# A change to a kernel

A Trainium2 kernel in raw Bass. Each change is traced through the code before it is run; then its result is given, and at the end why.

## The inputs

From the reference program:

~~~python
D_MODEL = 1024
BATCH = 1
SEQ = 1024
DEPTH = 2
DEC_BATCH = 8
DEC_SEQ = 16
PAST_LEN = 256
CHUNK = 64
N_A_LAYERS = DEPTH // 2
N_B_LAYERS = DEPTH - N_A_LAYERS
EPS = 1e-6
GLA_HEADS = 4
GLA_DK = D_MODEL // 2 // GLA_HEADS
GLA_DV = D_MODEL // GLA_HEADS
GLA_GATE_RANK = 16
GLA_TAU = 16.0
GLA_BLOCK = 64
GLA_IN = 2 * GLA_HEADS * GLA_DK + 2 * GLA_HEADS * GLA_DV + GLA_GATE_RANK
ATT_HEADS = 16
ATT_DH = D_MODEL // ATT_HEADS
N_PAST_CHUNKS = 8
BAND_PAST = N_PAST_CHUNKS * CHUNK
BAND = BAND_PAST + CHUNK
REL_CLIP = 128
NEG_INF = -1e30
D_FF = -(-8 * D_MODEL // (3 * 256)) * 256
kernel_name = "yoco_gla_chunkband_stream_step"
_drawn_inputs = setup_inputs
def setup_inputs(seed: int = 0) -> dict:
    key = jax.random.key(seed)
    ks = jax.random.split(key, 24)
    f32 = jnp.float32
    win = min(BAND_PAST, PAST_LEN)
    nrm = lambda k, shape, s: jax.random.normal(k, shape, f32) * s
    return {
        "x_prompt": nrm(ks[0], (BATCH, SEQ, D_MODEL), 1.0),
        "x_sample": nrm(ks[1], (DEC_BATCH, DEC_SEQ, D_MODEL), 1.0),
        "state_gla": nrm(ks[2], (N_A_LAYERS, DEC_BATCH, GLA_HEADS, GLA_DK, GLA_DV), 1.0),
        "cache_k": nrm(ks[3], (DEC_BATCH, win, ATT_HEADS, ATT_DH), 1.0),
        "cache_v": nrm(ks[4], (DEC_BATCH, win, ATT_HEADS, ATT_DH), 1.0),
        "norm_mix": 1.0 + nrm(ks[5], (DEPTH, D_MODEL), 0.02),
        "norm_ffn": 1.0 + nrm(ks[6], (DEPTH, D_MODEL), 0.02),
        "norm_final": 1.0 + nrm(ks[7], (D_MODEL,), 0.02),
        "gla_w_in": nrm(ks[8], (N_A_LAYERS, D_MODEL, GLA_IN), D_MODEL ** -0.5),
        "gla_w_gate2": nrm(ks[9], (N_A_LAYERS, GLA_GATE_RANK, GLA_HEADS * GLA_DK), GLA_GATE_RANK ** -0.5),
        "gla_b_gate": nrm(ks[10], (N_A_LAYERS, GLA_HEADS * GLA_DK), 0.1),
        "gla_norm": 1.0 + nrm(ks[11], (N_A_LAYERS, GLA_HEADS * GLA_DV), 0.02),
        "gla_w_out": nrm(ks[12], (N_A_LAYERS, GLA_HEADS * GLA_DV, D_MODEL), (GLA_HEADS * GLA_DV) ** -0.5),
        "kv_norm": 1.0 + nrm(ks[13], (D_MODEL,), 0.02),
        "w_kv": nrm(ks[14], (D_MODEL, 2 * ATT_HEADS * ATT_DH), D_MODEL ** -0.5),
        "attn_w_q": nrm(ks[15], (N_B_LAYERS, D_MODEL, ATT_HEADS * ATT_DH), D_MODEL ** -0.5),
        "attn_rel_bias": nrm(ks[16], (N_B_LAYERS, ATT_HEADS, 2 * REL_CLIP + 1), 0.5),
        "attn_w_out": nrm(ks[17], (N_B_LAYERS, ATT_HEADS * ATT_DH, D_MODEL), (ATT_HEADS * ATT_DH) ** -0.5),
        "ffn_w_gate": nrm(ks[18], (DEPTH, D_MODEL, D_FF), D_MODEL ** -0.5),
        "ffn_w_up": nrm(ks[19], (DEPTH, D_MODEL, D_FF), D_MODEL ** -0.5),
        "ffn_w_down": nrm(ks[20], (DEPTH, D_FF, D_MODEL), D_FF ** -0.5),
    }
def setup_inputs(seed=0):
    import zlib
    import numpy as np
    out = dict(_drawn_inputs(seed))
    spreads = {}
    factors = {'norm_ffn': 2.968, 'norm_final': 8.212, 'gla_norm': 4.575, 'kv_norm': 7.534}
    for name, (base, spread) in spreads.items():
        noise = np.random.default_rng([zlib.crc32(name.encode()), seed]).standard_normal(out[name].shape)
        drawn = base * np.exp(spread * noise) if base else spread * noise
        out[name] = __import__('jax').numpy.asarray(drawn.astype(out[name].dtype))
    for name, factor in factors.items():
        out[name] = (out[name] * factor).astype(out[name].dtype)
    return out
~~~

## The kernel

This version passes the check below. Parts that the changes do not touch are left out, as marked.

~~~python
from contextlib import ExitStack, contextmanager
import concourse.bass as bass
from concourse import mybir
F32 = mybir.dt.float32
F32R = mybir.dt.float32r
I32 = mybir.dt.int32
ALU = mybir.AluOpType
ACT = mybir.ActivationFunctionType
P = 128
D = 1024
DK = D // P
SEQ = 1024
DEC_B, DEC_S = 8, 16
DEC = DEC_B * DEC_S
TOK = SEQ + DEC
NT = TOK // P
GRP = 384
# ... lines 18 to 23 stand in the diff
PAIRS = HEADS // 2
PAST = 256
CHUNK = 64
# ... lines 27 to 32 left out
HALF = TOK // 2
GS, AHEAD = 3, 2
O_PARTS = [(h, slice(c * (DK // 2), (c + 1) * (DK // 2)), slice(g * (HALF // 2), (g + 1) * (HALF // 2)))
# ... lines 36 to 39 left out
def operands(nc, S, ctx, tag):
    S.x_hi = ctx.enter_context(nc.sbuf_tensor(f"{tag}_x_hi", [P, DK, TOK], F32R))
    S.x_lo = ctx.enter_context(nc.sbuf_tensor(f"{tag}_x_lo", [P, DK, TOK], F32R))
def f32(ap):
    return ap.bitcast(F32)
@contextmanager
def semaphores(nc):
    made = []
    def sem(name):
        made.append(nc.alloc_semaphore(name))
        return made[-1]
    yield sem
# ... lines 52 to 57 left out
def begin(nc, S, a):
    with semaphores(nc) as sem:
        made, strip_in, strip_made, strip_kept = (
            sem(n) for n in ("consts_made", "strip_in", "strip_made", "strip_kept"))
        x_in = [sem(f"x_in{i}") for i in range(NT)]
# ... lines 63 to 68 stand in the diff
            strip = ctx.enter_context(nc.sbuf_tensor("bias_strip", [HEADS, STRIP], F32))
            xt = ctx.enter_context(nc.sbuf_tensor("x_rows", [P, NT, D], F32))
            ps = ctx.enter_context(nc.psum_tensor("x_ps", [P, 2, D], F32))
            block = ctx.enter_context(nc.Block())
            rows = [a["x_prompt"][0, i * P:(i + 1) * P, :] for i in range(NT - 1)]
# ... lines 74 to 80 stand in the diff
                    sp.dma_start(xt[:, i, :], rows[i]).then_inc(x_in[i], 16)
                    if i == 0:
                        sp.dma_start(S.gains[:, G_MIX0, :], a["norm_mix"][0].rearrange("(k p) -> p k", p=P),
                                     allow_slow_non_contiguous=True).then_inc(gain_in, 16)
                        sp.dma_start(table[:], a["attn_rel_bias"][0]).then_inc(strip_in, 16)
                    if i == 3:
                        sp.dma_start(a_raw.rearrange("p (k n) -> p k n", n=RANK), w_in[:, :, GLA_IN - RANK:]).then_inc(a_in, 16)
# ... lines 88 to 101 left out
            def _(act):
                act.wait_ge(gain_in, 16)
                for t in range(2):
                    act.wait_ge(taken, NG * (t + 1))
                    for k in range(DK):
                        cols = slice(t * GRP, (t + 1) * GRP)
                        m = act.activation(S.mix_x_hi[:, k, cols], S.res[:, k, cols], ACT.Copy,
                                           scale=S.gains[:, G_MIX0, k:k + 1])
# ... lines 110 to 116 stand in the diff
                for i in range(NT):
                    dve.wait_ge(turned, i + 1)
                    dve.tensor_copy(S.res[:, :, i * P:(i + 1) * P],
                                    ps[:, i % 2, :].rearrange("p (k t) -> p k t", t=P)).then_inc(taken, 1)
                    if i == 1:
                        dve.wait_ge(strip_in, 16)
                        dve.tensor_scalar(strip[:, STRIP_C:], table[:, ::-1], -1.0, None, ALU.mult).then_inc(strip_made, 1)
                        dve.tensor_scalar(strip[:, :STRIP_C], table[:, 2 * CLIP:].to_broadcast([HEADS, STRIP_C]), -1.0,
                                          None, ALU.mult).then_inc(strip_made, 1)
            @block.gpsimd
            def _(pool):
# ... lines 128 to 153 left out
                step(pool.memset(S.stream[:], 1.0))
                step(pool.affine_select(S.stream[:], S.stream[:], [[-DEC_S, DEC_B]], ALU.is_ge, 0.0, base=0,
# ... lines 156 to 163 stand in the diff
    def __init__(self, nc, S, sem, ctx, tag, gain, sums, spread, final=False, acc=None):
        self.S, self.gain, self.sums, self.spread, self.final = S, gain, sums, spread, final
        self.squared, self.paired, self.added = sem(f"{tag}_squared"), sem(f"{tag}_paired"), sem(f"{tag}_added")
        self.summed, self.rooted, self.inverse = sem(f"{tag}_summed"), sem(f"{tag}_rooted"), sem(f"{tag}_inverse")
        self.diagonal, self.spread_out = sem(f"{tag}_diagonal"), sem(f"{tag}_spread")
        self.normed, self.rounded = sem(f"{tag}_normed"), sem(f"{tag}_rounded")
        self.low = [sem(f"{tag}_low{i}") for i in range(2)]
        self.work = ctx.enter_context(nc.sbuf_tensor(f"{tag}_work", [P, self.BUFS, GRP], F32))
        self.acc = ctx.enter_context(nc.sbuf_tensor(f"{tag}_acc", [P, NG, GRP], F32)) if acc is None else acc
        self.rms = ctx.enter_context(nc.sbuf_tensor(f"{tag}_rms", [P, NT], F32))
    def chunk(self, tensor, c):
        t, k = divmod(c, DK)
        return tensor[:, k, t * GRP:(t + 1) * GRP]
# ... lines 177 to 182 left out
    def squares(self, act):
        for q in range(NG * DK // 2):
# ... lines 185 to 187 left out
            act.activation(self.work[:, q % 2 * 2:q % 2 * 2 + 2, :], self.S.res[:, 2 * i:2 * i + 2, t * GRP:(t + 1) * GRP],
                           ACT.Square).then_inc(self.squared, 1)
    def root(self, act):
        act.wait_ge(self.summed, NG)
        act.activation(self.rms[:], self.sums[:, :NT], ACT.Sqrt, bias=self.S.eps[:], scale=1.0 / D).then_inc(self.rooted, 1)
    def round(self, act):
        for c in range(NG * DK):
            act.wait_ge(self.normed, c + 1)
            act.copy(self.chunk(self.S.x_hi, c), self.work[:, c % self.BUFS, :]).then_inc(self.rounded, 1)
# ... lines 197 to 199 left out
    def sum_all(self, pe):
        for t in range(NG):
            pe.wait_ge(self.added, (t + 1) * DK // 2)
            for i in range(NG):
                tile = t * NG + i
                m = pe.matmul(self.sums[:, tile:tile + 1], self.acc[:, t, i * P:(i + 1) * P], self.S.ones[:, :1])
            m.then_inc(self.summed, 1)
    def spread_all(self, pe):
        for t in range(NG):
            pe.wait_ge(self.diagonal, t + 1)
            pe.matmul(self.spread[t], self.S.ones[:], self.acc[:, t, :]).then_inc(self.spread_out, 1)
# ... lines 211 to 213 left out
    def statistics(self, dve):
        for q in range(NG * DK // 2):
            t, i = divmod(q, DK // 2)
            a, b = self.work[:, q % 2 * 2, :], self.work[:, q % 2 * 2 + 1, :]
            dve.wait_ge(self.squared, q + 1)
            if i == 0:
                dve.tensor_tensor(self.acc[:, t, :], a, b, ALU.add).then_inc(self.added, 1)
# ... lines 221 to 224 left out
            dve.tensor_tensor(self.acc[:, t, :], self.acc[:, t, :], a, ALU.add).then_inc(self.added, 1)
# ... lines 226 to 228 left out
        for t in range(NG):
            dve.tensor_tensor(self.acc[:, t, :].rearrange("p (i c) -> p i c", c=P),
                              self.S.ident[:].unsqueeze(1).to_broadcast([P, NG, P]),
                              self.rms[:, t * NG:(t + 1) * NG].unsqueeze(2).to_broadcast([P, NG, P]),
                              ALU.mult).then_inc(self.diagonal, 1)
    def normalise(self, dve):
        for c in range(NG * DK + 2):
            if c < NG * DK:
# ... lines 237 to 239 left out
                if not self.final and c >= self.BUFS:
                    by, done = self.splitter(c - self.BUFS)
                    dve.wait_ge(self.low[by], done + 1)
                x = self.chunk(self.S.res, c)
                out = x if self.final else self.work[:, c % self.BUFS, :]
                if self.gain is None:
                    dve.tensor_tensor(out, x, self.spread[t], ALU.mult).then_inc(self.normed, 1)
                else:
                    dve.scalar_tensor_tensor(out, x, self.S.gains[:, self.gain, k:k + 1], self.spread[t], ALU.mult,
                                             ALU.mult).then_inc(self.normed, 1)
            if c >= 2 and not self.final and self.splitter(c - 2)[0] == 0:
                self.split(dve, c - 2)
    def split(self, engine, c):
        engine.wait_ge(self.rounded, c + 1)
        engine.tensor_tensor(self.chunk(self.S.x_lo, c), self.work[:, c % self.BUFS, :], f32(self.chunk(self.S.x_hi, c)),
                             ALU.subtract).then_inc(self.low[self.splitter(c)[0]], 1)
# ... lines 256 to 259 left out
    def ready(self, pe, t):
# ... lines 261 to 263 left out
        for by in range(2):
            pe.wait_ge(self.low[by], sum(self.splitter(c)[0] == by for c in range((t + 1) * DK)))
class LateNorm(Norm):
    def __init__(self, nc, S, sem, ctx, tag, gain, sums, spread, acc=None):
        super().__init__(nc, S, sem, ctx, tag, gain, sums, [spread[t % len(spread)] for t in range(NG)], acc=acc)
        self.places = len(spread)
        self.kept = sem(f"{tag}_kept")
# ... lines 271 to 282 left out
    def split(self, dve, t):
        for c in range(t * DK, (t + 1) * DK):
# ... lines 285 to 291 left out
            m.then_inc(self.low[0], 1)
    def keep(self, act):
        for t in range(NG):
            act.wait_ge(self.spread_out, t + 1)
            act.copy(self.work[:, t, :], self.spread[t]).then_inc(self.kept, 1)
    def spread_all(self, pe):
        for t in range(NG):
# ... lines 299 to 301 left out
            pe.matmul(self.spread[t], self.S.ones[:], self.acc[:, t, :]).then_inc(self.spread_out, 1)
    def ready(self, pe, t):
        pe.wait_ge(self.low[0], (t + 1) * DK)
class FirstNorm(LateNorm):
    def split(self, dve, t):
        for c in range(t * DK, (t + 1) * DK):
# ... lines 308 to 311 left out
            dve.scalar_tensor_tensor(lo, x, self.S.gains[:, self.gain, k:k + 1], f32(hi), ALU.mult, ALU.subtract
                                     ).then_inc(self.low[0], 1)
    def ready(self, pe, t, k=DK - 1):
        pe.wait_ge(self.low[0], t * DK + k + 1)
class PreparedNorm(LateNorm):
    def round_last(self, act):
        for t in range(NG):
            c = t * DK + DK - 1
            act.copy(self.chunk(self.S.x_hi, c), self.chunk(self.S.res, c)).then_inc(self.rounded, 1)
    def square_last(self, act, place):
        act.activation(place, self.S.res[:, DK - 1, :], ACT.Square).then_inc(self.squared, 1)
    def split(self, dve, t):
        for c in range(t * DK, (t + 1) * DK):
# ... lines 325 to 327 left out
            dve.tensor_tensor(lo, x, f32(hi), ALU.subtract).then_inc(self.low[0], 1)
    def gather_last(self, dve, place):
        total = self.acc[:].rearrange("p t g -> p (t g)")
        dve.wait_ge(self.squared, 1)
        dve.tensor_tensor(total, total, place, ALU.add).then_inc(self.added, 1)
# ... lines 333 to 338 left out
    def invert(self, dve):
# ... lines 340 to 342 left out
        for t in range(NG):
            dve.tensor_tensor(self.acc[:, t, :].rearrange("p (i c) -> p i c", c=P),
                              self.S.ident[:].unsqueeze(1).to_broadcast([P, NG, P]),
                              self.rms[:, t * NG:(t + 1) * NG].unsqueeze(2).to_broadcast([P, NG, P]),
                              ALU.mult).then_inc(self.diagonal, 1)
    def ready(self, pe, t, k):
        pe.wait_ge(self.low[0], t * DK + k + 1)
def keep_strips(sp, S, quarter):
    h = slice(quarter * HEADS // 4, (quarter + 1) * HEADS // 4)
    sp.dma_start(S.strips[h], S.strip_rows[h].unsqueeze(1).to_broadcast([HEADS // 4, P, STRIP])).then_inc(S.strips_kept, 16)
# ... lines 353 to 360 left out
def fetch_out_operands(sp, dst, S, n):
    h, k, cols = O_PARTS[n]
    return sp.dma_start(dst[h][:, k, cols], S.o_rows.rearrange("(k p) t -> p k t", p=P)[
        :, k, h * HALF + cols.start:h * HALF + cols.stop])
def ffn(nc, S, tag, w_out, gain, w_gate, w_up, w_down, y_rows=None, first_weights=(), under_way=()):
    NB = 288
# ... lines 367 to 381 left out
    TOKEN_PARTS = [slice(0, 512), slice(512, 1024), slice(1024, TOK)] if y_rows else THIRDS
# ... lines 383 to 399 left out
    SEQ = [(i, n, b) for i in range(FT) for n, b in schedule(i)] + DOWN
# ... lines 401 to 424 left out
    with semaphores(nc) as sem:
        def s(name):
            return sem(f"{tag}_{name}")
# ... lines 428 to 454 left out
        with ExitStack() as ctx:
            x_sum = S.ahead
            x_lo = ctx.enter_context(nc.sbuf_tensor(f"{tag}_x_lo", [P, 2, 7, KH, NB], F32R))
            with nc.sbuf_tensor(f"{tag}_w_whole", [P, R_OUT, 512], F32) as w_sum:
# ... lines 459 to 493 left out
            def bank(*x):
                if len(x) == 2:
                    cols = tokens_of(*x)
# ... lines 497 to 734 left out
            def _(pe):
# ... lines 736 to 751 left out
                def sum_out(n):
# ... lines 753 to 761 left out
                    cols = slice(g * NB, (g + 1) * NB)
# ... lines 763 to 850 left out
            def _(act):
# ... lines 852 to 882 left out
                def round_o(n):
                    h, k, cols = O_PARTS[n]
# ... lines 885 to 1007 left out
                def y_scale(t, m):
                    act.wait_ge(added, ADDED[len(UNITS) - DK + m, t])
                    x = S.res[:, m, TOKEN_PARTS[t]]
                    width = TOKEN_PARTS[t].stop - TOKEN_PARTS[t].start
# ... lines 1012 to 1046 left out
            def _(dve):
# ... lines 1048 to 1055 left out
                def difference(b, o, x, y, after=None):
                    if after:
                        dve.wait_ge(x_made, STEPS[b, after])
                    dve.tensor_tensor(x_place(2, b, o), x_place(2, b, x), x_place(2, b, y), ALU.subtract).then_inc(x_made, 1)
                def low(b, o):
                    dve.wait_ge(x_rounded, ROUNDS[b, o])
                    dve.wait_ge(x_made, STEPS[b, READ_BY[o]])
                    dve.tensor_tensor(x_place(1, b, o), x_place(2, b, o), f32(x_place(0, b, o)),
                                      ALU.subtract).then_inc(x_made, 1)
# ... lines 1065 to 1112 left out
                def hidden(i, b, h):
# ... lines 1114 to 1116 left out
                    dve.tensor_tensor(g, g, sets[b][:, P1 if h else U, :], ALU.mult).then_inc(hid_done[b], 1)
                def low_o(n):
                    h, k, cols = O_PARTS[n]
                    dve.wait_ge(o_rounded, n + 1)
                    dve.tensor_tensor(o_lo[h][:, k, cols], o_raw[h][:, k, cols], f32(o_hi[h][:, k, cols]),
                                      ALU.subtract).then_inc(o_low, 1)
# ... lines 1123 to 1223 left out
                def y_gather(t, m):
# ... lines 1225 to 1228 left out
                    width = TOKEN_PARTS[t].stop - TOKEN_PARTS[t].start
                    dve.wait_ge(y_gathered, t * DK + m)
                    total = y_sums[t % 2][:, :width]
                    dve.tensor_tensor(total, total, y_squares[m % 2][:, :width], ALU.add).then_inc(y_gathered, 1)
# ... lines 1233 to 1236 left out
                def y_take(i):
# ... lines 1238 to 1242 left out
                    dve.tensor_scalar(yt[i % 3], y_turn[1], y_rms[:, i:i + 1], None, ALU.mult).then_inc(y_taken[1], 1)
# ... lines 1244 to 1264 left out
def mixer(nc, S, a, tag):
# ... lines 1266 to 1268 left out
    VW = GLA_DV
    VT = VW // P
    BLK = GLA_BLOCK
    NB = SEQ // BLK
# ... lines 1273 to 1305 left out
        kind, h, _ = x
# ... lines 1307 to 1338 left out
    with semaphores(nc) as sem:
        def s_(name):
            return sem(f"{tag}_{name}")
        spilled, small_in, gains_in = s_("res_kept"), s_("small_in"), s_("gains_in")
        loaded = [s_(f"w_loaded{i}") for i in range(ST)]
        w_rounded, w_split = s_("w_rounded"), s_("w_split")
        filled = s_("sums_filled")
        done = {"a": s_("a_done"), "k": s_("kq_done"), "v": s_("v_done"), "g": s_("g_done")}
        done["q"] = done["k"]
        turn_filled = s_("turn_filled")
        taken = [s_(f"turn_taken{i}") for i in range(2)]
        softplus, decay, grown, scaled, lasts = (s_(n) for n in ("softplus", "decay", "grown", "scaled", "lasts"))
# ... lines 1351 to 1356 stand in the diff
        rooted, inverse, gated = s_("rooted"), s_("inverse"), s_("gated")
        m_ready = s_("mixed_ready")
        m_sent, st_in, st_out = S.mixed_sent, s_("state_in"), S.states_out
        with ExitStack() as ctx:
            def sb(name, shape, dt=F32):
                return ctx.enter_context(nc.sbuf_tensor(f"{tag}_{name}", shape, dt))
            def pb(name, shape):
                return ctx.enter_context(nc.psum_tensor(f"{tag}_{name}", shape, F32))
            sb("front", [P, 2 * DK * TOK + 6 * D])
            S.x_hi, S.x_lo, stage, w_hi, w_lo = S.mix_x_hi, S.mix_x_lo, S.mix_stage, S.mix_w_hi, S.mix_w_lo
            wv_hi, wv_lo = sb("wv_hi", [P, 2, D], F32R), sb("wv_lo", [P, 2, D], F32R)
            flat = S.res[:].rearrange("p k t -> p (k t)")
            v = flat[:, :2 * TOK].rearrange("p (i d) -> p i d", d=VW)
            gate = flat[:, 2 * TOK:4 * TOK].rearrange("p (i d) -> p i d", d=VW)
# ... lines 1371 to 1378 stand in the diff
            soft, least, ln, b_sum = (sb(n, [P, GRP]) for n in ("soft", "least", "ln", "b"))
            eb = sb("eb", [P, 2, GRP])
            last = sb("eb_last", [P, 2, NB + DEC_B])
# ... lines 1382 to 1387 left out
            st = sb("state", [P, STATES, VW])
            st_fin = sb("state_last", [P, VW])
            sc = sb("scores", [P, 3, P])
# ... lines 1391 to 1396 stand in the diff
            ups = pb("update_ps", [P, 2, 512])
            tps = pb("turn_ps", [P, 2, 512])
            stream_banks = (sps[:], ops[:], ups[:, 0, :], ups[:, 1, :])
            norm = FirstNorm(nc, S, sem, ctx, f"{tag}_norm", G_MIX0, tps[:, 0, :], [tps[:, 1, :GRP]], acc)
# ... lines 1401 to 1404 left out
            def width(x):
                return VW if x[0] in "vg" else GRP
# ... lines 1407 to 1413 stand in the diff
                engine.wait_ge(taken[FILL[x] % 2], FILL[x] // 2 + 1)
            def weights(x):
# ... lines 1416 to 1422 stand in the diff
                return stage[:, UNIT[x] % ST, :DK * RANK if x[0] == "a" else D]
            def block_tokens(i):
# ... lines 1425 to 1430 left out
            def _(sp):
                fetched = [MADE]
                def fetch(x):
# ... lines 1434 to 1439 left out
                    if kind in "vg":
                        col = 2 * NQK + (NV if kind == "g" else 0) + h * VW
                        src = w_in[:, 4 * half:4 * half + 4, col:col + VW]
                    elif kind == "a":
                        src = w_in[:, :, GLA_IN - RANK:]
                    else:
                        col = (NQK if kind == "k" else 0) + h * P
# ... lines 1447 to 1456 left out
                def send_streams(h, part):
                    sp.wait_ge(stepped, h * (NB + DEC_B) + NB + part.stop)
                    sp.dma_start(a["state_gla_sample"][0, part, h, :, :].rearrange("b k v -> k b v"), st_s[:, part]
# ... lines 1460 to 1466 stand in the diff
                             ).then_inc(small_in, 16)
                sp.dma_start(S.res_rows, S.res[:]).then_inc(spilled, 16)
# ... lines 1469 to 1510 left out
            def _(pool):
                def split_unit_(x):
# ... lines 1513 to 1515 left out
                    pool.tensor_tensor(lo, staged(x), f32(hi), ALU.subtract).then_inc(w_split, 1)
                def make_k2(n):
                    h, i = at_slot(n)
                    t = i // NG
                    pool.wait_ge(done["k"], COUNT["k", h, t])
# ... lines 1521 to 1524 left out
                    pool.tensor_tensor(k2[:, n % 2, :].rearrange("p (n t) -> p n t", t=length),
                                       kq[:, 0, i * P:(i + 1) * P].rearrange("p (n t) -> p n t", t=length),
                                       last[:, h % 2, first:first + blocks].unsqueeze(2).to_broadcast([P, blocks, length]),
                                       ALU.mult).then_inc(k2_made, 1)
                def spread_queries(h):
                    pool.wait_ge(done["k"], COUNT["q", h, NG - 1])
# ... lines 1531 to 1537 left out
                def spread_values(h):
                    pool.wait_ge(done["v"], COUNT["v", h, SAMPLE])
                    if h:
                        pool.wait_ge(u_filled, h * NT)
# ... lines 1542 to 1547 stand in the diff
                pool.wait_ge(parity_made, 1)
                pool.tensor_tensor(parity[:], parities[:, 0], parities[:, 1], ALU.add).then_inc(parity_made, 1)
                pool.wait_ge(parity_made, 2)
# ... lines 1551 to 1564 left out
            def _(pe):
                def piece(x, first, last_):
                    kind, h, t = x
                    n = PLACE[x]
                    if first == 0:
# ... lines 1570 to 1574 left out
                        if old is not None:
                            pe.wait_ge(done[ITEMS[old][0]], COUNT[ITEMS[old]])
                    dst = sums_bank(x)
                    for k in range(first, last_):
                        if kind in "vg":
                            cols, w = slice(t * P, (t + 1) * P), slice(k % 4 * VW, (k % 4 + 1) * VW)
                            m = product(pe, dst, S.x_hi[:, k, cols], S.x_lo[:, k, cols], wv_hi[:, k // 4, w],
                                        wv_lo[:, k // 4, w], k == 0, k == DK - 1)
# ... lines 1583 to 1589 stand in the diff
                                        k == 0, k == DK - 1)
                    if last_ == DK:
                        m.then_inc(filled, 1)
# ... lines 1593 to 1595 left out
                        pe.wait_ge(taken[n % 2], n // 2)
                    return tps[:, n % 2, :]
                def fill(x):
# ... lines 1599 to 1605 stand in the diff
                    elif kind == "k":
                        pe.wait_ge(k2_made, n + 1)
                        m = pe.transpose(bank(x)[:, :P], k2[:, n % 2, :], S.ident[:])
                    else:
                        pe.wait_ge(gated, n + 1)
                        dst = bank(x)
                        for j in range(VT):
                            m = pe.transpose(dst[:, j * P:(j + 1) * P], og[:, n % 3, j * P:(j + 1) * P], S.ident[:])
                    m.then_inc(turn_filled, 1)
                def scores(s):
                    h, i = at_slot(s)
                    pe.wait_ge(done["q"], COUNT["q", h, i // NG])
# ... lines 1618 to 1621 left out
                    else:
                        for x in BEGIN[2:HELD]:
                            pe.wait_ge(done[x[0]], COUNT[x])
                    cols = slice(i * P, (i + 1) * P)
                    pe.matmul(sps[:, :P], kq[:, 0, cols], kq[:, 1, cols]).then_inc(s_filled, 1)
                def update(s):
                    h, i = at_slot(s)
                    is_taken(pe, ("k", s))
                    if i == 0:
                        pe.wait_ge(done["v"], COUNT["v", h, NT - 1])
# ... lines 1632 to 1711 left out
            def _(act):
                def round_weights(x):
# ... lines 1714 to 1717 left out
                    act.copy(weights(x)[0], staged(x)).then_inc(w_rounded, 1)
                def take_v(x):
# ... lines 1720 to 1724 left out
                    act.activation(v[:, i, :], sums_bank(x), ACT.Copy, scale=norm.rms[:, i:i + 1]).then_inc(done["v"], 1)
                def take_gate(x):
# ... lines 1727 to 1730 left out
                    act.activation(gate[:, i, :], sums_bank(x), ACT.Silu, scale=norm.rms[:, i:i + 1]).then_inc(done["g"], 1)
# ... lines 1732 to 1744 left out
                def take(x):
# ... lines 1746 to 1748 left out
                    if kind == "l":
# ... lines 1750 to 1752 left out
                        act.activation(soft[:], src[:, :GRP], ACT.Identity, bias=bg[:, h:h + 1]).then_inc(softplus, 1)
                        act.activation(ln[:], src[:, :GRP], ACT.Abs, bias=bg[:, h:h + 1]).then_inc(signal, 1)
                    elif kind == "k":
                        if n >= 2:
                            act.wait_ge(u_filled, n - 1)
                        act.copy(k2t[:, n % 2, :], src[:, :P]).then_inc(signal, 1)
# ... lines 1759 to 1773 left out
                def grow(n):
                    act.wait_ge(decay, 3 * n + 3)
                    if n:
                        act.wait_ge(done["q"], COUNT["q", (n - 1) // NG, (n - 1) % NG])
# ... lines 1778 to 1785 left out
                norm.keep(act)
                act.wait_ge(norm.inverse, 1)
# ... lines 1788 to 1794 stand in the diff
                    round_weights(x)
                for t in range(NG):
                    take(("l", t))
# ... lines 1798 to 1827 left out
                    take(("o", (H - 1) * NT + i))
                    send_mixed(act, (H - 1) * NT + i)
            @block.vector
# ... lines 1831 to 1844 stand in the diff
                    dve.tensor_tensor(least[:], least[:], ln[:], ALU.subtract).then_inc(decay, 1)
                    dve.wait_ge(decay, 3 * n + 2)
                    if n:
                        dve.wait_ge(grown, 2 * n)
                    dve.tensor_tensor_scan(b_sum[:], reset[:, t // 2, :], least[:], 0.0, ALU.mult, ALU.add
                                           ).then_inc(decay, 1)
                def scales(n):
# ... lines 1852 to 1863 left out
                    for c in range(2):
                        dve.tensor_tensor(eb[:, c, :], eb[:, c, :], norm.work[:, t, :], ALU.mult).then_inc(scaled, 1)
                def take_kq(x):
# ... lines 1867 to 1879 left out
                    dst = kq[:, 1 if kind == "q" else 0, t * GRP:(t + 1) * GRP]
                    if kind == "q":
                        m = dve.scalar_tensor_tensor(dst, sums_bank(x), GLA_DK ** -0.5, eb[:, 0, :], ALU.mult, ALU.mult)
                    else:
                        m = dve.tensor_tensor(dst, sums_bank(x), eb[:, 1, :], ALU.mult)
                    m.then_inc(done["k"], 1)
# ... lines 1886 to 1892 left out
                def step(s):
                    h, i = at_slot(s)
                    dve.wait_ge(u_filled, s + 1)
                    for c in range(2):
# ... lines 1897 to 1909 left out
                        else:
                            m = dve.scalar_tensor_tensor(dst, st[:, n % STATES, :], last[:, h % 2, n:n + 1], src,
                                                         ALU.mult, ALU.add)
                        m.then_inc(stepped, 1)
                def step_stream(h, n):
                    dve.wait_ge(u_filled, (h + 1) * NT)
                    dve.wait_ge(o_filled, (h + 1) * NT)
                    dve.scalar_tensor_tensor(st_s[:, n, :], st_s[:, n, :], last[:, h % 2, NB + n:NB + n + 1],
                                             stream_banks[n // 2][:, n % 2 * VW:(n % 2 + 1) * VW],
                                             ALU.mult, ALU.add).then_inc(stepped, 1)
# ... lines 1920 to 1925 left out
                def gate_out(n):
                    h, i = at_slot(n)
                    last_head = h == H - 1
                    if i % NG == 0 if last_head else i == 0:
# ... lines 1930 to 1933 left out
                        dve.wait_ge(done["g"], COUNT["g", h, part.stop - 1])
                    if n >= 3:
                        dve.wait_ge(turn_filled, FILL["o", n - 3] + 1)
                    dve.scalar_tensor_tensor(og[:, n % 3, :], o[:, i, :], rms[:, i:i + 1], gate[:, i, :], ALU.mult,
                                             ALU.mult).then_inc(gated, 1)
# ... lines 1939 to 1946 left out
                for t in range(1, NG):
                    norm.split(dve, t)
# ... lines 1949 to 1954 stand in the diff
                    decays(t)
                    scales(t)
# ... lines 1957 to 1983 left out
def attention(nc, S, a, tag):
# ... lines 1985 to 1994 left out
    VW = 2 * P
# ... lines 1996 to 1999 left out
    def width(j):
        return P * min(j + 1, BAND_T) if j < PROMPT else SW
    def parts(j):
        w = width(j)
# ... lines 2004 to 2051 left out
        kind, n, _ = x
# ... lines 2053 to 2072 left out
    with semaphores(nc) as sem:
        spilled = sem("att_res_kept")
        loaded = [sem(f"att_w_loaded{i}") for i in range(ST)]
        w_scaled, w_rounded, w_split = sem("att_w_scaled"), sem("att_w_rounded"), sem("att_w_split")
        filled = sem("att_sums_filled")
        qk_done, v_done = sem("att_qk_done"), sem("att_v_done")
        bias_in, bias_s_in, masked, masked_s = (sem(f"att_{n}") for n in ("bias_in", "bias_s_in", "masked", "masked_s"))
        kc_in, vc_in = sem("att_kcache_in"), sem("att_vcache_in")
        qz_done = sem("att_qz")
        s_filled, biased = sem("att_scores_filled"), sem("att_biased")
        exped, inverse, scaled = sem("att_exp"), sem("att_inverse"), sem("att_probs")
        turn_filled = sem("att_turn_filled")
        taken = [sem(f"att_turn_taken{i}") for i in range(2)]
        o_ready = sem("att_o_ready")
        o_sent = S.turned_sent
        rows_ready, rows_sent = sem("att_rows_ready"), sem("att_rows_sent")
        v_sent = [sem(f"att_v_sent{i}") for i in range(2)]
        with ExitStack() as ctx:
            def sb(name, shape, dt=F32):
                return ctx.enter_context(nc.sbuf_tensor(f"att_{name}", shape, dt))
            def pb(name, shape):
                return ctx.enter_context(nc.psum_tensor(f"att_{name}", shape, F32))
# ... lines 2095 to 2117 left out
            norm = PreparedNorm(nc, S, sem, ctx, f"{tag}_norm", None, tps[:, 0, :], [tps[:, 1, :GRP], tps[:, 0, :GRP]], squares)
# ... lines 2119 to 2121 left out
            def sums_bank(n, w):
                if n < 4:
                    return sps[:, n // 2, n % 2 * 512:n % 2 * 512 + w]
                return gps[:, n % 2, :w]
# ... lines 2126 to 2132 left out
            def _(sp):
# ... lines 2134 to 2182 left out
                def keep_rows(stream):
                    for nm in "kv":
                        old, new = (a[n].rearrange("b s h d -> b (s h d)")[stream:stream + 1]
                                    for n in (f"cache_{nm}", f"cache_{nm}_sample"))
                        sp.dma_start(new[:, :(PAST - DEC_S) * D], old[:, DEC_S * D:]).then_inc(S.caches_kept, 16)
# ... lines 2188 to 2319 left out
            def _(pe):
                def piece(x, first, last):
# ... lines 2322 to 2333 left out
                    if kind == "v":
                        dst, cols = sums_bank(at, VW), slice(t * P, (t + 1) * P)
# ... lines 2336 to 2339 left out
                    else:
                        dst, cols, slot = sums_bank(at, GRP), slice(t * GRP, (t + 1) * GRP), "kq".index(kind)
# ... lines 2342 to 2589 left out
            def _(dve):
                def take_qk(x):
                    kind, p, t = x
                    cols = slice(t * GRP, (t + 1) * GRP)
# ... lines 2594 to 2657 left out
def build(nc, a):
    with ExitStack() as ctx:
        def sb(name, shape, dt=F32):
            return ctx.enter_context(nc.sbuf_tensor(name, shape, dt))
        def dram(name, shape):
            return nc.dram_tensor(name, shape, F32, kind="Internal").ap()
        S = Shared()
        with nc.sbuf_tensor("spare_below", [P, 2 * TOK], F32), nc.sbuf_tensor("spare", [P, 2, 2, 512], F32R) as S.spare:
            pass
        S.res = sb("res", [P, DK, TOK])
        S.ident, S.ones, S.eps = sb("ident", [P, P]), sb("ones", [P, P]), sb("eps", [P, 1])
        S.causal, S.stream, S.own_mask = sb("causal", [P, 2, P]), sb("stream", [P, DEC_B]), sb("own_mask", [P, 2, P])
        S.gains = sb("gains", [P, 6, DK])
        with nc.sbuf_tensor("first_operands", [P, 2, 7, DK // 2, HALF // 2], F32) as S.ahead:
            pass
        with ExitStack() as front:
            def first(name, shape, dt=F32):
                return front.enter_context(nc.sbuf_tensor(f"mix_{name}", shape, dt))
# ... lines 2676 to 2678 left out
        with ExitStack() as front:
            def early(name, shape, dt=F32):
                return front.enter_context(nc.sbuf_tensor(f"att_{name}", shape, dt))
# ... lines 2682 to 2686 left out
        S.o_rows = dram("o_rows", [D, TOK])
        S.res_rows = dram("res_rows", [P, DK, TOK])
        S.hid_rows = dram("hid_rows", [D_FF // P, P, TOK])
        S.strip_rows = dram("strip_rows", [HEADS, STRIP])
        S.strips = dram("strips", [HEADS, P, STRIP])
        S.caches_kept, S.strips_kept = nc.alloc_semaphore("caches_kept"), nc.alloc_semaphore("strips_kept")
        S.ahead_go, S.ahead_o = ([nc.alloc_semaphore(f"{n}{i}") for i in range(AHEAD)] for n in ("ahead_go", "ahead_o"))
        S.mixed_sent = [nc.alloc_semaphore(f"mixed_sent{i}") for i in range(3)]
        S.states_out = nc.alloc_semaphore("states_out")
        S.turned_sent = [nc.alloc_semaphore(f"turned_sent{i}") for i in range(3)]
# ... lines 2697 to 2727 left out
~~~

## The check

Each version is built for the chip and then run in the instruction-level simulator with its race detector on. The run must end, and the outputs must be finite and agree with the reference within bounds. A version can fail by a data race, a semaphore race, a deadlock, NaN or inf, wrong values, a read of memory that it has not written, or a refusal by the build. The simulator fills memory that was never written with NaN and refuses most reads of bytes that still belong to an earlier tile.

## Change 1, to the kernel above

~~~diff
--- before.py
+++ after.py
@@ -18,6 +18,7 @@
 NG = TOK // GRP
 EPS = 1e-6
 GLA_H, GLA_DK, GLA_DV, GLA_BLOCK, GLA_TAU, RANK = 4, 128, 256, 64, 16.0, 16
+STACK = 96
 NQK, NV = GLA_H * GLA_DK, GLA_H * GLA_DV
 GLA_IN = 2 * NQK + 2 * NV + RANK
 HEADS, DH = 16, 64
@@ -63,6 +64,7 @@
         turned, taken = sem("x_turned"), sem("x_taken")
         gain_in, a_in = sem("first_gain_in"), sem("a_w_in")
         rounded, a_rounded, a_split = sem("x_rounded"), sem("a_w_rounded"), sem("a_w_split")
+        a_cleared = sem("a_w_cleared")
         with ExitStack() as ctx:
             ctx.enter_context(nc.sbuf_tensor("begin_front", [P, 2 * DK * TOK + 6 * D], F32))
             table = ctx.enter_context(nc.sbuf_tensor("bias_table", [HEADS, 2 * CLIP + 1], F32))
@@ -74,7 +76,10 @@
             rows.append(a["x_sample"].rearrange("b s d -> (b s) d"))
             IDENT = 2
             w_in = a["gla_w_in"][0].rearrange("(k p) n -> p k n", p=P)
-            a_raw, a_hi, a_lo = (S.mix_stage[:, 0, :DK * RANK], S.mix_w_hi[:, 0, :DK * RANK], S.mix_w_lo[:, 0, :DK * RANK])
+            a_raw = S.mix_stage[:, 0, :DK * RANK]
+            a_hi, a_lo = (w[:, 0, :DK * STACK].rearrange("p (k c n) -> p k c n", k=DK, c=STACK // RANK)
+                          for w in (S.mix_w_hi, S.mix_w_lo))
+            a_thrice = a_raw.rearrange("p (k n) -> p k n", n=RANK).unsqueeze(2).to_broadcast([P, DK, 3, RANK])
             @block.sync
             def _(sp):
                 for i in range(NT):
@@ -110,7 +115,8 @@
                     m.then_inc(rounded, 1)
                     if t == 0:
                         act.wait_ge(a_in, 16)
-                        act.copy(a_hi, a_raw).then_inc(a_rounded, 1)
+                        act.wait_ge(a_cleared, 2)
+                        act.copy(a_hi[:, :, ::2], a_thrice).then_inc(a_rounded, 1)
                 act.wait_ge(rounded, 2)
             @block.vector
             def _(dve):
@@ -156,8 +162,11 @@
                                         channel_multiplier=1))
                 step(pool.affine_select(S.stream[:], S.stream[:], [[DEC_S, DEC_B]], ALU.is_ge, 0.0,
                                         base=DEC_S - 1, channel_multiplier=-1))
+                for x in (a_hi, a_lo):
+                    pool.memset(x[:, :, 1::2].bitcast(F32), 0.0).then_inc(a_cleared, 1)
+                pool.wait_ge(a_cleared, 2)
                 pool.wait_ge(a_rounded, 1)
-                pool.tensor_tensor(a_lo, a_raw, f32(a_hi), ALU.subtract).then_inc(a_split, 1)
+                pool.tensor_tensor(a_lo[:, :, ::2], a_thrice, f32(a_hi[:, :, ::2]), ALU.subtract).then_inc(a_split, 1)
                 pool.wait_ge(a_split, 1)
 class Norm:
     BUFS = 4
@@ -1351,6 +1360,7 @@
         prepared = s_("prepared")
         k2_made, spread_made, qz_made = s_("k2_made"), s_("spread_made"), s_("qz_made")
         parity_made = s_("parity_made")
+        w2_cleared, w2_in, w2_made, rank_made = s_("w2_cleared"), s_("w2_in"), s_("w2_made"), s_("rank_made")
         s_filled, masked = s_("scores_filled"), s_("masked")
         u_filled, stepped = s_("update_filled"), s_("stepped")
         o_filled, o_kept, squared = s_("out_filled"), s_("out_kept"), s_("squared")
@@ -1371,8 +1381,8 @@
             o = flat[:, 4 * TOK:6 * TOK].rearrange("p (i d) -> p i d", d=VW)
             kq = flat[:, 6 * TOK:].rearrange("p (n t) -> p n t", t=TOK)
             acc = sb("squares", [P, NG, GRP])
-            rank = acc[:RANK].rearrange("p n t -> p (n t)")
-            w2 = sb("w_gate2", [RANK, NQK])
+            rank = sb("rank", [STACK, TOK], F32R)
+            w2 = sb("w_gate2", [STACK, NQK], F32R)
             bg = sb("b_gate", [P, H])
             ng = sb("norm_gain", [P, H * VT])
             reset = sb("reset", [P, 2, GRP])
@@ -1391,6 +1401,7 @@
             sq = sb("square", [P, VW])
             ss, rms = sb("sums", [P, NT]), sb("rms", [P, NT])
             og = sb("out_gated", [P, 3, VW])
+            w2_raw = og[:STACK].rearrange("p n d -> p (n d)")[:, :NQK]
             mix = sb("mixed", [P, 3, VT, P])
             gps = pb("sums_ps", [P, 2, 512])
             sps, ops = pb("score_ps", [P, 512]), pb("out_ps", [P, 512])
@@ -1407,7 +1418,7 @@
             def sums_bank(x):
                 n = PLACE[x]
                 place = (gps[:, 0], gps[:, 1], sps[:], ops[:], ups[:, 0], ups[:, 1])[n] if n < HELD else gps[:, n % 2]
-                return place[:RANK if x[0] == "a" else P, :width(x)]
+                return place[:STACK if x[0] == "a" else P, :width(x)]
             def turn_bank(x):
                 return tps[:, FILL[x] % 2, :]
             def is_taken(engine, x):
@@ -1416,7 +1427,7 @@
                 kind, _, half = x
                 if kind in "vg":
                     return wv_hi[:, half, :], wv_lo[:, half, :]
-                n = (DK * RANK) if kind == "a" else D
+                n = (DK * STACK) if kind == "a" else D
                 slot = 1 if kind == "q" else 0
                 return w_hi[:, slot, :n], w_lo[:, slot, :n]
             def staged(x):
@@ -1460,7 +1471,9 @@
                                  ).then_inc(st_out, 16)
                 for x in UNITS[MADE:MADE + ST]:
                     fetch(x)
-                sp.dma_start(w2[:], a["gla_w_gate2"][0]).then_inc(small_in, 16)
+                sp.wait_ge(w2_cleared, 1)
+                for n in range(3):
+                    sp.dma_start(w2_raw[2 * n * RANK:(2 * n + 1) * RANK], a["gla_w_gate2"][0]).then_inc(w2_in, 16)
                 sp.dma_start(bg[:], a["gla_b_gate"].rearrange("l (h p) -> p (l h)", p=P), allow_slow_non_contiguous=True
                              ).then_inc(small_in, 16)
                 sp.dma_start(ng[:], a["gla_norm"].rearrange("l (n p) -> p (l n)", p=P), allow_slow_non_contiguous=True
@@ -1542,6 +1555,7 @@
                     for c in range(2):
                         pool.tensor_tensor(vs[:, c, :], v[:, SAMPLE, :], parity[:, c:c + 1].to_broadcast([P, VW]),
                                            ALU.mult).then_inc(spread_made, 1)
+                pool.memset(w2_raw, 0.0).then_inc(w2_cleared, 1)
                 pool.memset(qz[:], 0.0).then_inc(qz_made, 1)
                 pairs = S.stream[:].rearrange("p (a c) -> p a c", c=2)
                 pool.tensor_tensor(parities[:], pairs[:, :2], pairs[:, 2:], ALU.add).then_inc(parity_made, 1)
@@ -1583,7 +1597,7 @@
                         else:
                             if kind == "a":
                                 norm.ready(pe, t, k)
-                            wide = RANK if kind == "a" else P
+                            wide = STACK if kind == "a" else P
                             cols, w = slice(t * GRP, (t + 1) * GRP), slice(k * wide, (k + 1) * wide)
                             hi, lo = weights((kind, h, 0))
                             m = product(pe, dst, hi[:, w], lo[:, w], S.x_hi[:, k, cols], S.x_lo[:, k, cols],
@@ -1599,7 +1613,7 @@
                     kind, n = x
                     if kind == "l":
                         h, t = divmod(n, NG)
-                        pe.wait_ge(small_in, 48)
+                        pe.wait_ge(w2_made, 2)
                         pe.wait_ge(done["a"], t + 1)
                         dst = bank(x)
                         m = pe.matmul(dst[:, :GRP], w2[:, h * P:(h + 1) * P], rank[:, t * GRP:(t + 1) * GRP])
@@ -1788,7 +1802,9 @@
                 act.wait_ge(spilled, 16)
                 for x in UNITS[3:5]:
                     round_weights(x)
-                act.wait_ge(small_in, 48)
+                act.wait_ge(small_in, 32)
+                act.wait_ge(w2_in, 48)
+                act.copy(w2[:], w2_raw).then_inc(w2_made, 1)
                 for i in range(NT):
                     take_v(("v", 0, i))
                 for x in UNITS[5:EARLY]:
@@ -1831,14 +1847,25 @@
             def _(dve):
                 def take_rank(t):
                     x = ("a", 0, t)
+                    cols, high, low = slice(t * GRP, (t + 1) * GRP), slice(0, 4 * RANK), slice(4 * RANK, STACK)
                     dve.wait_ge(filled, PLACE[x] + 1)
-                    dve.tensor_tensor(rank[:, t * GRP:(t + 1) * GRP], sums_bank(x), norm.work[:RANK, t, :],
-                                      ALU.mult).then_inc(done["a"], 1)
+                    if t:
+                        dve.wait_ge(done["a"], t)
+                    dve.tensor_tensor(least[low], sums_bank(x)[low], norm.work[low, t, :], ALU.mult).then_inc(rank_made, 1)
+                    dve.tensor_tensor(rank[high, cols], sums_bank(x)[high], norm.work[high, t, :], ALU.mult
+                                      ).then_inc(rank_made, 1)
+                    dve.wait_ge(rank_made, 3 * t + 2)
+                    dve.tensor_copy(rank[low, cols], least[low]).then_inc(rank_made, 1)
+                    dve.wait_ge(rank_made, 3 * t + 3)
+                    dve.tensor_tensor(rank[low, cols], least[low], f32(rank[low, cols]), ALU.subtract
+                                      ).then_inc(done["a"], 1)
                 def decays(n):
                     h, t = divmod(n, NG)
                     dve.wait_ge(softplus, 3 * n + 1)
                     if n:
                         dve.wait_ge(decay, 3 * n)
+                    else:
+                        dve.wait_ge(done["a"], NG)
                     dve.tensor_scalar(least[:], soft[:], 0.0, None, ALU.min).then_inc(decay, 1)
                     dve.wait_ge(softplus, 3 * n + 3)
                     dve.wait_ge(decay, 3 * n + 1)
@@ -1949,6 +1976,9 @@
                 norm.statistics(dve)
                 dve.wait_ge(norm.kept, NG)
                 dve.wait_ge(spilled, 16)
+                low = slice(2 * RANK, 3 * RANK)
+                dve.wait_ge(w2_made, 1)
+                dve.tensor_tensor(w2[low], w2_raw[low], f32(w2[low]), ALU.subtract).then_inc(w2_made, 1)
                 for t in range(NG):
                     take_rank(t)
                 for t in range(NG):
~~~

### Trace

**Step 1. The hunks in order.**
- `STACK = 96`: six groups of 16.
- `begin`: new semaphore `a_cleared`. `a_hi`/`a_lo` become `[P, 8, 6, 16]` views of slot 0 of `mix_w_hi`/`mix_w_lo`, and `a_thrice` is `a_raw` with a step-0 axis of 3.
- ACT: waits for `a_cleared` 2, then copies to groups 0, 2, 4.
- Pool: clears groups 1, 3, 5 of both and writes the low parts.
- `mixer`: semaphores `w2_cleared`, `w2_in`, `w2_made`, `rank_made`.
- `rank` becomes its own `[96, 1152]` F32R tensor and no longer a view of `acc`. `w2` becomes `[96, 512]` F32R. `w2_raw` is a view of `og`.
- `sums_bank`, `weights`, `piece`: width 96 for kind `a`.
- SP: three `w2_raw` DMAs; `small_in` loses one DMA.
- Pool: memset of `w2_raw`.
- PE `fill`: waits for `w2_made` 2.
- ACT: `small_in` 32, `w2_in` 48, copy to `w2`.
- DVE: `take_rank` in four operations, a wait in `decays`, a subtraction on `w2` rows 32-47.

**Step 2. Layout of the stacked weights.** `DK * STACK` is 768 of 1024 columns in slot 0. The view is `(k c n)` with k-step 96, and `piece` slices `k * wide` with `wide = 96`, so slice k holds groups 0-5 of that k. Groups 0, 2, 4 hold the weights, so PSUM rows 0-15, 32-47 and 64-79 each receive the same rank product, and rows 16-31, 48-63 and 80-95 receive zero. Are all 768 columns written in both tensors? Odd groups come from `pool.memset(x[:, :, 1::2]...)`, even ones from `act.copy` and `pool.tensor_tensor`. No column is left unwritten.

**Step 3. Order in `begin`.** Pool's two memsets raise `a_cleared` to 2; ACT waits for 2 before its copy; Pool waits for 2, then for `a_rounded` 1. Could this cycle? Printed Pool work before the memsets is the mask steps, and none of those printed waits on the ACT copy. ACT's own prior waits are on `gain_in` and `a_in`, from SP's DMAs, and on `taken`, from DVE. The graph is acyclic there. `a_raw` stays flat, so the SP line `a_raw.rearrange("p (k n) -> p k n", n=RANK)` still fits.

**Step 4. Operand legality.** Each operand of the Pool subtraction has free dims 8, 3, 16. The Trainium skill's DVE scalar-operands page describes the tensor-tensor layout as three 3-D patterns, and three free dims fit that; the partition comes from dim 0. The step-0 axis is on an input only. The memset writes zeros through an F32 bitcast of an F32R tensor; zero needs no rounding. The Trainium skill does not say whether the builder objects to an F32 producer for an F32R operand, so this leaves some risk but no fault.

**Step 5. Algebra of `w2` and `rank`.** DMAs n = 0, 1, 2 fill rows 0-15, 32-47 and 64-79 of `w2_raw`; the memset zeros the rest. `act.copy(w2[:], w2_raw)` rounds all 96 rows. DVE replaces rows 32-47 with raw minus rounded. `rank` rows 0-63 are rounded, rows 64-95 are value minus rounded. The contraction is high·high + low(w2)·high(rank) + high(w2)·low(rank). Only low·low is dropped, a second-order term. Values hold.

**Step 6. `take_rank` by hand.**
- t = 0: `least[64:96]` and `rank[0:64]` are written, `rank_made` 2. The wait is 3·0+2 = 2. The copy makes 3, the wait is 3, and the subtraction makes `done["a"]` 1.
- t = 1: waits for `done["a"]` 1, so the earlier read of `least` has ended; then 5, wait 5, 6, wait 6.
- t = 2: 8, wait 8, 9, wait 9, `done["a"]` 3.

Does `done["a"]` still free the PSUM bank? Both PSUM reads are inside the counts that the subtraction waited for. Does `decays(0)` overwrite `least` too soon? Its new `dve.wait_ge(done["a"], NG)` bars that. SBUF inputs pair rows 64 with 64, and 32 with 32, so the different-quadrant case of the VectorE page does not arise.

**Step 7. Bytes of `w2_raw` inside `og`.** Pool's memset is first among its printed calls; SP waits for `w2_cleared` 1 before the DMAs. ACT waits for `w2_in` 48, the full count of three DMAs, which matches the DMA page's demand for full increments. DVE's read follows `w2_made` 1, after ACT. The first `og` overwrite is `gate_out(0)`. Can it precede a read? ACT's read ended before DVE passed `w2_made` 1, and DVE's own read is far earlier on its queue; attention work consumed by `gate_out` also depends on PE, whose decay fill waits for `w2_made` 2. The alias is ordered.

**Step 8. Counts.** `small_in` had three DMAs, 48; `bg` and `ng` remain, 32, and the ACT wait says 32. PE dropped its `small_in` wait; `bg` is read by ACT, after its own. `w2_made` 1 can only be met by ACT's copy, since DVE's increment follows that wait. No count is ambiguous.

**Step 9. New edge ACT → DVE.** DVE now waits for the `w2` copy before `take_rank`, and the copy follows `round_weights` of `UNITS[3:5]`. Could those need PE work beyond the six held items, which needs `done["a"]`? If slot 0 is rewritten, it needs the three `a` products, and `sums_bank` gives the first `HELD` places separate banks. If a unit had to wait for all nine v tiles, `take_v` stands after that point on ACT, so the earlier version would have stuck as well. The waits in `round_weights` and the `UNITS` order are left out; no printed line makes a cycle.

**Step 10. Space.** `rank` adds 4608 bytes per partition; `w2` stays 2048. Printed tensors come to about 194,600 bytes: front 98,304, `wv` 16,384, `res` 36,864, `work` 6,144 and the rest. Against roughly 212,992 usable, some 18 KB remains for `st`, `st_s`, `qz`, `k2`, `vs` and others, whose declarations or sizes are left out. The total cannot be formed and could be close.

**Step 11. Weighing.** No printed line gives a race, a stale read or a wrong sum. The riskiest new access is `w2_raw` in `og`, closed by `sp.wait_ge(w2_cleared, 1)`, `act.wait_ge(w2_in, 48)` and `dve.wait_ge(w2_made, 1)`. What remains is the build: space and the F32 zeros in F32R operands. The forecast is that the version passes, with a build refusal as the main alternative.

Verdict before the run: it passes the check (chance of passing: 73 in 100).

### Result

The version passed the check. It also gave the right result on a Trainium2 chip.

## Why change 1 passed

A near version failed with a data race:

~~~text
RaceCondition: Single-core race (core 0)
WRITE(mix_least) without proper synchronization with prior op READ(mix_least) which is DVE instruction #78, but this WRITE is only synchronized with DVE instructions through #77.
Prior Instruction I-5115 : DVE TensorTensor wait:S[mix_rank_made]>=9 out=[dt.float32r@mix_rank_set+74496:[[1152, 32], [1, 384]]] in=[dt.float32@mix_least_set+24576:[[384, 32], [1, 384]], dt.float32@mix_rank_set+74496:[[1152, 32], [1, 384]]] op=AluOpType.subtract  update:S[mix_a_done]++1
[cut]
~~~

From that version to this one:

~~~diff
--- before.py
+++ after.py
@@ -1865,4 +1865,6 @@
                     if n:
                         dve.wait_ge(decay, 3 * n)
+                    else:
+                        dve.wait_ge(done["a"], NG)
                     dve.tensor_scalar(least[:], soft[:], 0.0, None, ALU.min).then_inc(decay, 1)
                     dve.wait_ge(softplus, 3 * n + 3)
~~~

The easiest place to break is `least`, which `take_rank` borrows as scratch while `decays` also writes it. In the last trip, t = 2, the subtraction into `rank[low, cols]` reads `least[low]` and raises `done["a"]` to 3.

The near version's message names that read and a later WRITE of `mix_least`; the writing instruction is in the part cut off. The prior operation waits for `mix_rank_made` 9, reads `mix_least` from partition 64 (24576 = 64 × 384), writes rank columns starting at 768 and updates `mix_a_done`. The later WRITE is synchronized only through DVE instruction #77, while the read is #78.

The WRITE is likely the first `dve.tensor_scalar(least[:], ...)` in `decays(0)`, since the differing lines stand just before it. The `softplus` wait there does not help: the PE fill for t = 0 waits only for `done["a"]` 1. With n = 0, `dve.wait_ge(decay, 3 * n)` is skipped.

The added `else: dve.wait_ge(done["a"], NG)` waits for 3, so #78 has finished. Trips t = 1 and 2 are covered by `if t: dve.wait_ge(done["a"], t)`.

The deciding rule comes from the message: a place on the same DVE queue does not order a write after an earlier read; a wait or an explicit drain must. The VectorE page measures the read-after-write case.

The trace in hindsight. Step 6 decided it: it asked whether `decays(0)` overwrites `least` too soon and closed the question with the new wait. Its counts recompute correctly: 2, 3; 5, 6; 8, 9; `done["a"]` 3.

Step 7 offers "far earlier on its queue" for DVE's read of `w2_raw`. That alone would not suffice under the message's rule; its other ground, the PE wait for `w2_made` 2, is the one that counts.

Step 9 rested on left-out lines (`round_weights`, the `UNITS` order, the value of `HELD`), and step 10 on left-out declarations. The pass settles both doubts, space and deadlock, and also step 4's doubt over F32 zeros in F32R tensors.

To carry over. When a change borrows an existing buffer as scratch, check that the first later write by its old user comes behind a wait that covers the scratch's last read, or behind an explicit drain, even when both run on VectorE.
